# A change to a kernel

A Trainium2 kernel in raw Bass. Each change is traced through the code before it is run; then its result is given, and at the end why.

## The inputs

From the reference program:

~~~python
D_MODEL = 1024
BATCH = 1
SEQ = 256
DEPTH = 1
EPS = 1e-6
CONV_WIDTH = 4
MIX_WIDTH = 2 * D_MODEL
ATT_HEAD_DIM = 64
ATT_WIDTH = MIX_WIDTH // 4
ATT_HEADS = ATT_WIDTH // ATT_HEAD_DIM
Q_BLOCK = 128
SSD_HEAD_DIM = 64
SSD_WIDTH = MIX_WIDTH // 2
SSD_HEADS = SSD_WIDTH // SSD_HEAD_DIM
SSD_GROUPS = 2
SSD_STATE = 128
SSD_CHUNK = 128
SSD_CONV_DIM = SSD_WIDTH + 2 * SSD_GROUPS * SSD_STATE
DT_MIN = 0.001
DT_MAX = 0.1
LRU_WIDTH = MIX_WIDTH // 4
LRU_BLOCKS = 8
LRU_BLOCK_DIM = LRU_WIDTH // LRU_BLOCKS
LRU_C = 8.0
IN_SIZES = (ATT_WIDTH, ATT_WIDTH, ATT_WIDTH, ATT_WIDTH, ATT_HEADS,
            SSD_WIDTH, SSD_CONV_DIM, SSD_HEADS,
            LRU_WIDTH, LRU_WIDTH)
D_IN = sum(IN_SIZES)
DEPTH_2 = 2
MIX_WIDTH_2 = D_MODEL // 2
RET_HEAD_DIM = 128
RET_HEADS = MIX_WIDTH_2 // RET_HEAD_DIM
RET_CHUNK = 128
ROPE_BASE = 10000.0
RWKV_HEAD_DIM = 64
RWKV_HEADS = MIX_WIDTH_2 // RWKV_HEAD_DIM
DECAY_LORA = 64
AAA_LORA = 64
GATE_LORA = 128
CONV_WIDTH_2 = 3
N_GROUPS = 4
def setup_inputs(seed=0):
    out = dict(first_inputs(seed))
    for name, value in second_inputs(seed + 1).items():
        if name != "x":
            out[name + "_2"] = value
    return out
def setup_inputs(seed=0):
    import zlib
    import numpy as np
    out = dict(_drawn_inputs(seed))
    spreads = {}
    factors = {'q_norm_g': 7.177,
     'k_norm_g': 8.0,
     'ssd_conv_b': 2.712,
     'lru_b_a': 8.0,
     'lru_b_x': 8.0,
     'norm1_g_2': 4.027,
     'norm2_g_2': 4.43,
     'final_norm_g_2': 25.321,
     'b_ada_2': 3.425,
     'b_gate_2': 8.0,
     'ret_gn_g_2': 31.384,
     'rwkv_w_lora_2': 2.986,
     'rwkv_k_k_2': 200.0,
     'rwkv_k_a_2': 5.444,
     'rwkv_gn_g_2': 200.0,
     'b_router_group_2': 31.305,
     'b_router_expert_2': 21.041,
     'rwkv_w0_2': 3.062}
    for name, (base, spread) in spreads.items():
        noise = np.random.default_rng([zlib.crc32(name.encode()), seed]).standard_normal(out[name].shape)
        drawn = base * np.exp(spread * noise) if base else spread * noise
        out[name] = jnp.asarray(drawn.astype(out[name].dtype))
    for name, factor in factors.items():
        out[name] = (out[name] * factor).astype(out[name].dtype)
    return out
~~~

## The kernel

This version passes the check below. Parts that the changes do not touch are left out, as marked.

~~~python
import itertools
import math
from collections import namedtuple
from contextlib import ExitStack
import numpy as np
import concourse.bass as bass
from concourse import mybir
F32 = mybir.dt.float32
I32 = mybir.dt.int32
ALU = mybir.AluOpType
ACT = mybir.ActivationFunctionType
AX = mybir.AxisListType
P = 128
S = 256
NT = S // P
D = 1024
ND = D // P
EPS = 1e-6
LAYERS = 2
# ... lines 20 to 44 left out
N_E, N_G, FF = 32, 4, 512
# ... lines 46 to 50 left out
CHUNK = 64
# ... lines 52 to 54 left out
SLOTS = 3
SLAB = 4096
CAP = 32
QUAD = P // CAP
N_QUAD = N_E // QUAD
# ... lines 60 to 63 left out
def constants():
# ... lines 65 to 74 left out
    pair = lambda n: (r64 // (2 * n) == c64 // (2 * n)) & (r64 // n % 2 == 1) & (c64 // n % 2 == 0)
# ... lines 76 to 103 left out
    at, out = 0, {}
# ... lines 105 to 108 left out
def chain(eng, sem, past=0):
# ... lines 110 to 115 left out
class Core:
# ... lines 117 to 122 left out
    def const(self, name):
        at, n = self.columns[name]
        return self.consts[:, at:at + n]
    def clear(self, sems):
        self.nc.all_engine_barrier()
        numbers = [sem.num for sem in sems]
        assert numbers == list(range(numbers[0], numbers[0] + len(numbers)))
        self.nc.sync.sem_clear(range(numbers[0], numbers[-1] + 1))
        self.nc.all_engine_barrier()
        for sem in reversed(sems):
            self.nc.release_semaphore(sem)
# ... lines 134 to 143 left out
ADA_SLOTS, ADA_COLS, ADA_ROWS = 3, 1024, 2
# ... lines 145 to 150 left out
    at = [COL_XBC + X_W, COL_XBC, COL_XBC + 512, COL_ZX, COL_ZX + 512, COL_Q, COL_Q + A_W, COL_XL,
          COL_Q + 2 * A_W, COL_Q + 3 * A_W, COL_ZL]
# ... lines 153 to 166 left out
FIRST_SIGNALS = (
# ... lines 168 to 180 left out
class First:
    def __init__(self, k, sem):
        self.k, self.nc, self.sem = k, k.nc, sem
# ... lines 184 to 190 left out
        k, nc, sem = self.k, self.nc, self.sem
# ... lines 192 to 214 left out
        k, nc, sem = self.k, self.nc, self.sem
# ... lines 216 to 230 left out
    def take_sums(self, act, steps):
        k, nc, sem = self.k, self.nc, self.sem
        for kind, g in steps:
            if kind == "turn":
                act.wait_ge(sem.mods_turned, g + 1)
                nc.scalar.activation(k.mods[:, 8 * g:8 * g + 8].rearrange("p (i c) -> p c i", c=2),
                                     k.ps[:, 7, 0:8].rearrange("p (c i) -> p c i", i=4), ACT.Copy).then_inc(sem.mods_copied, 1)
            else:
                act.wait_ge(sem.ada_summed, g + 1)
                nc.scalar.activation(k.ada_rows[:, :], k.ps[:, 7, 0:256], ACT.Copy).then_inc(sem.ada_stored, 1)
    def scale(self, dve, rows):
        k, nc, sem = self.k, self.nc, self.sem
        while self.rows < rows:
            n = self.rows
            g, j, p = n // ND, n % ND, n // ADA_ROWS
            if n % ADA_ROWS == 0:
                dve.wait_ge(sem.ada_loaded[p % ADA_SLOTS], 16 * (p // ADA_SLOTS + 1))
            if n == 0:
                dve.wait_ge(sem.c_done, 1)
            acc, w, c = k.ada_sum[:, g % 2, :], k.ada_ring[:, p % ADA_SLOTS, j % ADA_ROWS, :], k.c_silu[:, j:j + 1]
            if j:
                dve.wait_ge(sem.ada_step, n)
                ins = nc.vector.scalar_tensor_tensor(acc, w, c, acc, ALU.mult, ALU.add)
            else:
                if g >= 2:
                    dve.wait_ge(sem.ada_summed, g - 1)
                ins = nc.vector.tensor_scalar(acc, w, c, None, ALU.mult)
            ins.then_inc(sem.ada_step, 1)
            self.rows += 1
    def store(self, act, tiles):
        k, nc, sem = self.k, self.nc, self.sem
        while self.taken < tiles:
# ... lines 263 to 286 left out
            nc.scalar.activation(out, src, ACT.Copy).then_inc(sem.stored, 1)
            self.taken += 1
def first_loads(k, f, block):
    nc, io, sem = k.nc, k.io, f.sem
    slabs = first_slabs(k)
    ada = io["w_ada_2"].rearrange("l g j p (r c) -> l g j p r c", r=ADA_ROWS)
    pieces = [ada[l, g, j] for l in range(LAYERS) for g in range(N_ADA // LAYERS) for j in range(ND // ADA_ROWS)]
    @block.sync
    def _(sp):
# ... lines 296 to 303 left out
        def slab(s):
# ... lines 305 to 309 left out
            sp.dma_start(k.ring[:, s % SLOTS, :].rearrange("p (k c) -> p k c", k=n), slabs[s]).then_inc(sem.ring_loaded[s % SLOTS], 16)
# ... lines 311 to 323 left out
        sp.dma_start(k.pos[:, :], io["positions_2"][0].rearrange("(o s) -> o s", o=1).broadcast_to([P, S])).then_inc(sem.rows_loaded, 16)
# ... lines 325 to 336 left out
    nc, io, sem = k.nc, k.io, f.sem
# ... lines 338 to 344 left out
    at, cols, loads = ND, {"norm": k.cols[:, 0:ND]}, []
    for name, r, src in parts:
        cols[name] = k.cols[:, at:at + r]
# ... lines 348 to 350 left out
    f.cols, f.n_rows, f.row_loads = cols, at, loads
# ... lines 352 to 381 left out
def first_norm(k, f, block):
    nc, io, sem = k.nc, k.io, f.sem
    gain = k.cols[:, 0:ND]
    @block.scalar
    def _(act):
# ... lines 387 to 401 left out
        nc.scalar.activation(k.x_rstd[:, :], k.x_rstd[:, :], ACT.Ln, bias=k.eps[:, 0:1], scale=1.0 / D).then_inc(sem.rstd_ln, 1)
        act.wait_ge(sem.rstd_ln, 1)
        nc.scalar.activation(k.x_rstd[:, :], k.x_rstd[:, :], ACT.Exp, scale=-0.5).then_inc(sem.rstd_done, 1)
        act.wait_ge(sem.gain_copied, 1)
        for j in range(1, ND, 2):
            act.wait_ge(sem.u_turned, j + 1)
            nc.scalar.activation(k.u_in[:, j, :], k.ps[:, j, 0:S], ACT.Copy, scale=gain[:, j:j + 1]).then_inc(sem.u_right, 1)
    @block.tensor
    def _(pe):
        pe.wait_ge(sem.ident_loaded, 16)
        pe.wait_ge(sem.norm_loaded, 16)
        nc.tensor.transpose(k.ps[:, 7, 0:ND], k.rows[0:ND, :], k.const("ident")[0:ND, 0:ND]).then_inc(sem.gain_turned, 1)
# ... lines 414 to 421 left out
    def _(dve):
        dve.wait_ge(sem.gain_turned, 1)
        nc.vector.tensor_copy(gain, k.ps[:, 7, 0:ND]).then_inc(sem.gain_copied, 1)
        dve.wait_ge(sem.rstd_done, 1)
        for t in range(NT):
            ins = nc.vector.tensor_scalar(k.diag[:, t, :], k.const("ident"), k.x_rstd[:, t:t + 1], None, ALU.mult)
        ins.then_inc(sem.diag_done, 1)
        dve.wait_ge(sem.gain_copied, 1)
        for j in range(0, ND, 2):
            dve.wait_ge(sem.u_turned, j + 1)
            nc.vector.tensor_scalar(k.u_in[:, j, :], k.ps[:, j, 0:S], gain[:, j:j + 1], None, ALU.mult).then_inc(sem.u_left, 1)
def rotation_tables(k, f, dve):
    nc, sem = k.nc, f.sem
# ... lines 435 to 458 left out
def ssd_inputs(k, f, block):
    nc, io, sem, cols = k.nc, k.io, f.sem, f.cols
# ... lines 461 to 463 left out
    def _(pe):
# ... lines 465 to 468 left out
        nc.tensor.transpose(k.ps[:, 2, 0:n], k.rows[0:n, :], k.const("ident")[0:n, 0:n]).then_inc(sem.rows_turned, 1)
# ... lines 470 to 475 left out
            nc.tensor.transpose(k.ps[:, 2, i * 32:(i + 1) * 32], src, k.const("ident")[0:32, 0:32])
# ... lines 477 to 487 left out
            ins = nc.tensor.transpose(k.ps[:, 5, g * P:(g + 1) * P], xc[:, N_X + g, 0:P], k.const("ident"))
# ... lines 489 to 502 left out
    def _(act):
        f.store(act, 1)
        act.wait_ge(sem.sp_neg, 1)
        nc.scalar.activation(k.soft[0:ROW_F + A_H, 1, :], k.soft[0:ROW_F + A_H, 1, :], ACT.Exp).then_inc(sem.sp_exp, 1)
        act.wait_ge(sem.small_loaded, 64)
        nc.scalar.activation(k.row_p[0:X_H, 3:4], k.row_p[0:X_H, 3:4], ACT.Exp).then_inc(sem.rate_exp, 1)
# ... lines 509 to 520 left out
        nc.scalar.activation(k.lru_small[:, 1, :], k.lru_small[:, 1, :], ACT.Exp).then_inc(sem.lru_exp, 1)
        act.wait_ge(sem.sums_spread, 16)
        for i in range(2):
            nc.scalar.activation(k.grow[HALVES[i], :, :], k.cs_wide[HALVES[i], i::2, P:S], ACT.Exp).then_inc(sem.grow_done, 1)
# ... lines 525 to 602 left out
def ssd_scan(k, f, block):
    nc, io, sem, cols = k.nc, k.io, f.sem, f.cols
# ... lines 605 to 607 left out
    square, rstd = k.ssd_square, k.ssd_rstd
    @block.tensor
    def _(pe):
# ... lines 611 to 634 left out
        for g in range(X_G):
            f.fill(pe, (24, 26)[g])
            pe.wait_ge(sem.squared, g + 1)
# ... lines 638 to 641 left out
    def _(act):
# ... lines 643 to 649 left out
        nc.scalar.activation(k.state[:, :, :], k.ps[:, 2:4, :], ACT.Copy).then_inc(sem.state_copied, 1)
# ... lines 651 to 667 left out
        for g in range(X_G):
            act.wait_ge(sem.gated, g + 1)
            nc.scalar.activation(square[:, g, :, :], z[:, 4 * g:4 * g + 4, :], ACT.Square).then_inc(sem.squared, 1)
            f.store(act, (24, 26)[g])
        nc.scalar.preload_act_table_set("natural_log_exp_and_others")
        for g in range(X_G):
            act.wait_ge(sem.summed, g + 1)
            nc.scalar.activation(rstd[:, g, :], k.ps[:, (4, 6)[g], 0:S], ACT.Ln, bias=k.eps[:, 0:1]).then_inc(sem.ssd_ln, 1)
            act.wait_ge(sem.ssd_ln, g + 1)
            nc.scalar.activation(rstd[:, g, :], rstd[:, g, :], ACT.Exp, scale=-0.5).then_inc(sem.ssd_rstd, 1)
    @block.vector
    def _(dve):
# ... lines 680 to 697 left out
        for r in range(N_X):
# ... lines 699 to 701 left out
            pair = k.cb[:, r // 4 * NT:r // 4 * NT + NT, :].rearrange("p (o c) l -> p o c l", o=1).broadcast_to([P, 2, NT, P])
            nc.vector.tensor_tensor(lm[:, r % 2, :, :, :], lm[:, r % 2, :, :, :], pair, ALU.mult).then_inc(sem.masked, 1)
# ... lines 704 to 723 left out
def attention(k, f, block):
    nc, sem, cols = k.nc, f.sem, f.cols
# ... lines 726 to 737 left out
    def _(pe):
# ... lines 739 to 760 left out
        def turn_probs(j):
            pe.wait_ge(sem.scaled, j + 1)
# ... lines 763 to 767 left out
                    ins = nc.tensor.transpose(k.ps[:, 4 + i, b * P:(b + 1) * P], probs[:, j % 2, i, b * P:(b + 1) * P], k.const("ident"))
            ins.then_inc(sem.turned, 1)
# ... lines 770 to 791 left out
    def _(act):
        f.store(act, T_XL)
        act.wait_ge(sem.stored, T_XL)
        for n, src in enumerate((kk, q)):
            nc.scalar.activation(k.qk_square[:, n, :], flat(src), ACT.Square).then_inc(sem.qk_squared, 1)
            f.store(act, (30, 32)[n])
        for n in range(2):
            act.wait_ge(sem.qk_summed, n + 1)
            sq = k.qk_square[:, n, :]
            nc.scalar.activation(sq.rearrange("p (b s) -> p b s", b=2), k.ps[:, 2 + 2 * n:4 + 2 * n, :], ACT.Ln,
                                 bias=k.eps[:, 0:1]).then_inc(sem.qk_ln, 1)
            act.wait_ge(sem.qk_ln, n + 1)
            nc.scalar.activation(sq, sq, ACT.Exp, scale=-0.5).then_inc(sem.qk_rstd, 1)
        f.store(act, T_V)
        for j in range(N_A + 2):
            if j < N_A:
                for i in range(2):
                    act.wait_ge(sem.peak_done, 2 * j + i + 1)
                    for t, a, b in SPANS:
                        nc.scalar.activation(probs[:, j % 2, i, a:b], probs[:, j % 2, i, a:b], ACT.Exp, bias=k.peak[:, j, i, t:t + 1],
                                             accum_out=k.total[:, j, i, t:t + 1]).then_inc(sem.probs_done, 1)
            if 1 <= j <= N_A:
                act.wait_ge(sem.turned, j)
                if j >= 3:
                    act.wait_ge(sem.out_done, j - 2)
                nc.scalar.activation(probs_t[:, (j - 1) % 2, 1, :], k.ps[:, 5, 0:3 * P], ACT.Copy).then_inc(sem.copied_right, 1)
            f.store(act, done(j))
    @block.vector
    def _(dve):
        step = chain(dve, sem.peak_chain)
        step(nc.vector.tensor_scalar(cols["q_norm"], cols["q_norm"], A_D ** -0.5, None, ALU.mult))
        for n, (t, gain) in enumerate(((kk, "k_norm"), (q, "q_norm"))):
            dve.wait_ge(sem.qk_rstd, n + 1)
            nc.vector.scalar_tensor_tensor(flat(t), flat(t), cols[gain], k.qk_square[:, n, :], ALU.mult, ALU.mult).then_inc(sem.qk_ready, 1)
        f.scale(dve, 52)
        for j in range(N_A + 2):
# ... lines 828 to 838 left out
            if 1 <= j <= N_A:
                dve.wait_ge(sem.turned, j)
# ... lines 841 to 846 left out
            if j < N_A:
# ... lines 848 to 852 left out
                ins.then_inc(sem.scaled, 1)
# ... lines 854 to 856 left out
    nc, sem, cols = k.nc, f.sem, f.cols
# ... lines 858 to 871 left out
    nc, sem = k.nc, f.sem
# ... lines 873 to 875 left out
        ins = nc.tensor.transpose(k.ps[:, 1, g * P:g * P + n], k.layer_rows[0:n, g, :], k.const("ident")[0:n, 0:n])
    ins.then_inc(sem.layer_rows_turned, 1)
def modulation(k, f, dve):
    nc, sem = k.nc, f.sem
# ... lines 880 to 882 left out
        ins = nc.vector.tensor_copy(k.layer_cols[:, g * P:g * P + n], k.ps[:, 1, g * P:g * P + n])
    step(ins)
    dve.wait_ge(sem.mods_copied, N_ADA)
    for l, cols in enumerate(k.cols_2):
# ... lines 887 to 889 left out
        for n, name in enumerate(("norm1", "norm2")):
            scale = mod[:, (3 * n + 1) * ND:(3 * n + 2) * ND]
            ins = nc.vector.scalar_tensor_tensor(scale, scale, 1.0, cols[name], ALU.add, ALU.mult)
    step(ins)
def lru_and_out(k, f, block):
    nc, io, sem, cols = k.nc, k.io, f.sem, f.cols
# ... lines 896 to 936 left out
    def _(act):
# ... lines 938 to 951 left out
        nc.scalar.activation(a[:, :, :], r[:, :, :], ACT.Exp, scale=-1.0).then_inc(sem.a_done, 1)
# ... lines 953 to 956 left out
        for b in (1, 3):
            act.wait_ge(sem.x_summed, b + 1)
            nc.scalar.activation(k.x[:, 2 * b:2 * b + 2, :].rearrange("p j s -> p (j s)"), k.ps[:, 3 + b, :], ACT.Copy)
    @block.vector
    def _(dve):
# ... lines 962 to 967 left out
        f.scale(dve, 86)
# ... lines 969 to 977 left out
        f.scale(dve, 91)
# ... lines 979 to 982 left out
        f.scale(dve, 96)
# ... lines 984 to 994 left out
def first_memory(k):
    base = (k.nc.sbuf_base + 31) // 32 * 32
    end = [0]
    def at(name, kb, shape, dt=F32):
        end[0] = max(end[0], kb + math.prod(shape) / 256)
        return k.nc.alloc_sbuf_tensor_at(name, [P, *shape], dt, offset=base + int(kb * 1024))
    k.u_in, k.mix = at("u", 0, [ND, S]), at("mix", 8, [MIX // P, S])
    k.ada_ring, k.ada_sum = at("ada_ring", 24, [ADA_SLOTS, ADA_ROWS, ADA_COLS]), at("ada_sum", 48, [2, ADA_COLS])
    k.x_junk = at("x_squares", 8, [NT, D])
# ... lines 1004 to 1006 left out
    k.ada_rows, k.rows, k.cols = at("ada_rows", 57.5, [256]), at("rows", 58.5, [P]), at("cols", 59, [P])
# ... lines 1008 to 1014 left out
    k.layer_rows, k.pos = at("layer_rows", 67.75, [LAYERS * 2, P]), at("positions", 117.25, [S], I32)
# ... lines 1016 to 1026 left out
    k.qk_square = at("qk_square", 109.25, [2, D])
# ... lines 1028 to 1035 left out
def first_block(k):
    nc = k.nc
    first_memory(k)
    one = [nc.alloc_semaphore(name=n) for n in FIRST_SIGNALS]
    ring = [nc.alloc_semaphore(name=f"ring{i}_loaded") for i in range(SLOTS)]
    ada = [nc.alloc_semaphore(name=f"ada{i}_loaded") for i in range(ADA_SLOTS)]
    f = First(k, FirstSignals(*one, ring, ada))
    with nc.Block() as block:
        first_params(k, f, block)
        first_loads(k, f, block)
        first_norm(k, f, block)
        ssd_inputs(k, f, block)
# ... lines 1048 to 1054 stand in the diff
def expert_rows(io, l, g, part, first=0, count=4):
    rows = io[("w_exp_gate_2", "w_exp_up_2", "w_exp_down_2")[g % 3]][l, part, g // 3, :, first:first + count, :, :]
    return rows.rearrange("p j e c -> p (j e c)")
def half_place(k, i):
    return k.slots[:, i % PLACES, :]
# ... lines 1060 to 1071 left out
def mix_slabs_2(k, l):
# ... lines 1073 to 1076 left out
    for n in BRANCHES:
        slabs += [w_gate[l, :, :, n * D + i * 512:n * D + (i + 1) * 512] for i in range(2)]
# ... lines 1079 to 1101 left out
def turn(nc, k, out, src, half, by="ident_64"):
    return nc.tensor.matmul(out, src, k.const(by)[half, :], start=True, stop=True)
class Layer:
    def __init__(self, k, l, sems):
        self.k, self.l, self.nc = k, l, k.nc
        self.sem = sems
        self.past = Past(*(n * l for n in SIGNALS.values()))
        self.made = self.taken = 0
    def slab(self, i, cols):
        n = SLAB // cols if cols > 2 * P else ND
        return self.k.ring[:, (self.l * N_MIX + i) % SLOTS, 0:n * cols].rearrange("p (k c) -> p k c", k=n)
# ... lines 1113 to 1145 left out
    def store(self, act, place):
        k, nc = self.k, self.nc
        for t in range(N_RW + self.taken, FILLS[place] // ND):
# ... lines 1149 to 1151 left out
            if i < 8:
                ins = nc.scalar.activation(k.p_ret[:, i, :], src, ACT.Copy)
            elif i < 10:
                ins = nc.scalar.activation(k.v_ret[:, i - 8, :], k.ps[:, IN_BANK[t], :], ACT.Copy)
# ... lines 1156 to 1174 left out
                 ("final", ND, tile_rows(io["final_norm_g_2"]))]
        at, place = 2 * P * l, {}
# ... lines 1177 to 1184 left out
    k.cols_2 = where
    return loads, used
def layer_loads(k, y, block):
    l, sem, past, io = y.l, y.sem, y.past, k.io
    slabs = mix_slabs_2(k, l)
    @block.sync
    def _(sp):
# ... lines 1192 to 1229 left out
        if l:
            sp.wait_ge(sem.sums_done, past.sums_done)
# ... lines 1232 to 1262 left out
def norm_in(k, y, block):
    nc, sem, past = k.nc, y.sem, y.past
    mod = k.mod[:, y.l, :]
    @block.scalar
    def _(act):
# ... lines 1268 to 1270 left out
        act.wait_ge(sem.mean_done, past.mean_done + 1)
        nc.scalar.activation(k.rstd[:, :], k.ps[:, 2, 0:S], ACT.Ln, bias=k.eps[:, 0:1]).then_inc(sem.ln_done, 1)
        act.wait_ge(sem.ln_done, past.ln_done + 1)
        nc.scalar.activation(k.rstd[:, :], k.rstd[:, :], ACT.Exp, scale=-0.5).then_inc(sem.rstd_done, 1)
        for j in range(ND):
            act.wait_ge(sem.scaled, past.scaled + j + 1)
            nc.scalar.activation(k.h[:, j, :], k.h[:, j, :], ACT.Identity, bias=mod[:, j:j + 1]).then_inc(sem.h_ready, 1)
# ... lines 1278 to 1285 left out
    def _(dve):
        if y.l == 0:
            router_weights(k, y, dve)
        dve.wait_ge(sem.rstd_done, past.rstd_done + 1)
        for j in range(ND):
            nc.vector.scalar_tensor_tensor(k.h[:, j, :], k.x[:, j, :], mod[:, ND + j:ND + j + 1], k.rstd[:, :],
                                           ALU.mult, ALU.mult).then_inc(sem.scaled, 1)
        if y.l == 0:
            router_constants(k, y, dve)
def router_weights(k, y, dve):
    sem = y.sem
# ... lines 1297 to 1301 left out
        ins = dve.tensor_tensor(k.w_shift[:, l, :, :], k.w_router[:, l, :, :], by_row(mod[:, 0:ND], N_G + N_E), ALU.mult)
    ins.then_inc(sem.shift_ready, 1)
    dve.wait_ge(sem.shift_ready, 1)
    for l in range(LAYERS):
        gain = k.mod[:, l, 4 * ND:5 * ND]
        dve.tensor_tensor(k.w_router[:, l, :, :], k.w_router[:, l, :, :], by_row(gain, N_G + N_E), ALU.mult)
def router_products(k, y, pe):
    sem = y.sem
# ... lines 1310 to 1315 left out
    at = k.columns["by_8"][0] + P - P // ND
    for j in range(ND):
        ins = pe.matmul(rows, k.consts[:, at - P // ND * j:at - P // ND * j + P], spread[:, :, j, :], start=False,
                        stop=j == ND - 1, skip_group_check=True)
    ins.then_inc(sem.shift_done, 1)
def router_constants(k, y, dve):
    sem = y.sem
# ... lines 1323 to 1327 left out
def keep_busy(k, pe, bank, n):
    for _ in range(n):
        pe.matmul(k.ps[:, bank, 0:S], k.const("mean_d"), k.consts[:, 0:S], start=True, stop=True)
def squares(k, y, act):
    sem, past = y.sem, y.past
    for i in range(ND // 2):
        js = slice(2 * i, 2 * i + 2)
        if y.l:
            act.wait_ge(sem.x_updated, past.x_updated - ND + 2 * i + 2)
        act.activation(k.h[:, js, :], k.x[:, js, :], ACT.Square).then_inc(sem.squared, 1)
def mean_of_squares(k, y, pe):
    sem, past = y.sem, y.past
    for j in range(ND):
        if j % 2 == 0:
            pe.wait_ge(sem.squared, past.squared + j // 2 + 1)
        ins = pe.matmul(k.ps[:, 2, 0:S], k.const("mean_d"), k.h[:, j, :], start=j == 0, stop=j == ND - 1)
    ins.then_inc(sem.mean_done, 1)
def rwkv_inputs(k, y, block):
    nc, sem, past, cols = k.nc, y.sem, y.past, k.cols_2[y.l]
# ... lines 1347 to 1393 left out
    def _(act):
# ... lines 1395 to 1415 left out
        nc.scalar.activation(e[:, :, :], kh[:, :, :], ACT.Square).then_inc(sem.kk_sq, 1)
        keep(6)
        act.wait_ge(sem.g_done, past.g_done + 1)
        nc.scalar.activation(k.rwkv_gate[:, :, :], two(4), ACT.Copy).then_inc(sem.g_stored, 1)
        keep(7)
        act.wait_ge(sem.kk_clamped, past.kk_clamped + 1)
        nc.scalar.activation(e[:, :, :], e[:, :, :], ACT.Ln).then_inc(sem.kk_ln, 1)
        act.wait_ge(sem.kk_ln, past.kk_ln + 1)
        nc.scalar.activation(e[:, :, :], e[:, :, :], ACT.Exp, scale=-0.5).then_inc(sem.kk_rstd, 1)
# ... lines 1425 to 1427 left out
        nc.scalar.activation(e[:, :, :], dm[:, :, :], ACT.Exp, scale=-LW_SCALE).then_inc(sem.exps, 1)
        keep(10)
        act.wait_ge(sem.used, past.used + 2)
        nc.scalar.activation(e[:, :, :], dm[:, :, :], ACT.Exp, scale=LW_SCALE).then_inc(sem.exps, 1)
# ... lines 1432 to 1434 left out
        nc.scalar.activation(e[:, :, :], dm[:, :, :], ACT.Exp, scale=LW_SCALE).then_inc(sem.exps, 1)
        nc.scalar.activation(k.chunk_ends[:, :, :], k.chunk_ends[:, :, :], ACT.Exp, scale=LW_SCALE).then_inc(sem.ends_ready, 1)
# ... lines 1437 to 1455 left out
        at = chunks(cs[:, :, :])
# ... lines 1457 to 1501 left out
def rwkv_chunks(k, y, block):
    nc, sem, past = k.nc, y.sem, y.past
# ... lines 1504 to 1634 left out
    def _(act):
# ... lines 1636 to 1640 left out
        nc.scalar.activation(kb_tok[:, :, 2, :, :].rearrange("p n j d -> p n (j d)"), k.ps[:, 6:8, 0:N_M * CHUNK],
                             ACT.Copy).then_inc(sem.kb_stored, 1)
        y.store(act, "base")
        act.wait_ge(sem.base_back, past.base_back + 1)
        place(nc.scalar.activation, 1, ACT.Copy, scale=k.const("in_half_32")[:, 1:2]).then_inc(sem.base_placed, 1)
        for n in range(len(LEVELS)):
            for g in range(2):
                act.wait_ge(sem.z_done, past.z_done + 2 * n + g + 1)
                nc.scalar.activation(z[:, 2 * g:2 * g + 2, :, :].rearrange("p c j s -> p c (j s)"),
                                     k.ps[:, 2:4, 0:N_M * CHUNK], ACT.Copy).then_inc(sem.z_stored, 1)
# ... lines 1651 to 1677 left out
    def _(dve):
# ... lines 1679 to 1689 left out
        diag, turned, neg, x = k.base_diag, k.base_turned, k.base_neg, k.base_inv
# ... lines 1691 to 1702 left out
        nc.vector.tensor_scalar(neg[:, :, :], turned[:, :, 0:BASE], k.const("neg_half_16")[:, 0:1], None, ALU.mult).then_inc(sem.base_chain, 1)
# ... lines 1704 to 1714 left out
        while n < BASE:
            tops = range(0, BASE, 2 * n)
            for left in (True, False):
                for a in tops:
                    old, new = slice(a, a + n), slice(a + n, a + 2 * n)
                    part = half[:, a * n // 2:a * n // 2 + n * n].rearrange("p (i j) -> p i j", i=n)
                    if left:
                        one = neg[:, old, new].rearrange("p k (i o) -> p i o k", o=1)
                        two = x[:, old, old].rearrange("p k (o j) -> p o j k", o=1)
                    else:
                        one = x[:, new, new].rearrange("p i (o k) -> p i o k", o=1)
# ... lines 1726 to 1760 left out
        for c in range(NC):
# ... lines 1762 to 1764 left out
            if c < NC - 1:
                dve.wait_ge(sem.s_done, past.s_done + c + 1)
                scale = k.chunk_ends[:, c, :].rearrange("p (b i o) -> p b i o", b=2, o=1).broadcast_to([P, 2, 2, CHUNK])
# ... lines 1768 to 1770 left out
def rwkv_norm(k, y, block):
    nc, sem, past, cols = k.nc, y.sem, y.past, k.cols_2[y.l]
# ... lines 1773 to 1775 left out
    rstd = k.gram[:, 1, :, :, :, :].rearrange("p a b c d -> p (a b c d)")
# ... lines 1777 to 1787 left out
    def _(act):
        act.wait_ge(sem.y_stored, past.y_stored + NC)
        nc.scalar.activation(sq, y2, ACT.Square).then_inc(sem.rw_squared, 1)
        y.store(act, "mean")
        act.wait_ge(sem.rw_var, past.rw_var + 1)
        nc.scalar.activation(banks(rstd), k.ps[:, 4:6, :], ACT.Ln, bias=k.eps[:, 2:3]).then_inc(sem.rw_ln, 1)
        act.wait_ge(sem.rw_ln, past.rw_ln + 1)
        nc.scalar.activation(rstd, rstd, ACT.Exp, scale=-0.5).then_inc(sem.rw_rstd, 1)
# ... lines 1796 to 1808 left out
def retention(k, y, block):
    nc, sem, past, cols = k.nc, y.sem, y.past, k.cols_2[y.l]
    rot, tmp, sc, p = k.rot, k.rot_tmp, k.ret_scores, k.p_ret
    rows, sq, rstd = tmp[:, 0:4, :], tmp[:, 4:8, :], rot[:, 0:4, :]
# ... lines 1813 to 1843 left out
    def _(act):
# ... lines 1845 to 1847 left out
        nc.scalar.activation(banks(sq), k.ps[:, 2:4, :], ACT.Square).then_inc(sem.ret_squared, 1)
        y.store(act, "ret_out")
        act.wait_ge(sem.ret_var, past.ret_var + 1)
        nc.scalar.activation(banks(rstd), k.ps[:, 6:8, :], ACT.Ln, bias=k.eps[:, 1:2]).then_inc(sem.ret_ln, 1)
        act.wait_ge(sem.ret_ln, past.ret_ln + 1)
        nc.scalar.activation(rstd, rstd, ACT.Exp, scale=-0.5).then_inc(sem.ret_rstd, 1)
# ... lines 1854 to 1859 left out
    def _(dve):
# ... lines 1861 to 1873 left out
        nc.vector.tensor_tensor(v, v, k.v_mean[:, :, :].broadcast_to([P, NT * R_H, P]), ALU.subtract).then_inc(sem.ret_centred, 1)
        dve.wait_ge(sem.scores_done, past.scores_done + 1)
        at = k.columns["decay_0"][0]
# ... lines 1877 to 1881 left out
        nc.vector.tensor_tensor(banks(rows), k.ps[:, 2:4, :], banks(rstd), ALU.mult).then_inc(sem.ret_scaled, 1)
# ... lines 1883 to 1904 left out
def merge(k, y, block):
    nc, sem, past, cols = k.nc, y.sem, y.past, k.cols_2[y.l]
# ... lines 1907 to 1965 left out
    def _(act):
        for n in range(3):
            for j in range(ND):
# ... lines 1969 to 1974 left out
                nc.scalar.activation(gates[:, j, :], k.ps[:, t % 4, 0:S], ACT.Sigmoid,
                                     bias=cols["b_gate"][:, b:b + 1]).then_inc(sem.gate_stored, 1)
        nc.scalar.preload_act_table_set("natural_log_exp_and_others")
        for b in range(2):
            act.wait_ge(sem.x_turned, past.x_turned + b + 1)
            for t in range(NT):
                ins = nc.scalar.activation(k.squares[:, b, t, :], k.ps[:, 4 + 2 * t + b, :], ACT.Square,
                                           accum_out=k.square_sums[:, b, t:t + 1])
        ins.then_inc(sem.token_sums, 1)
        act.wait_ge(sem.token_sum, past.token_sum + 1)
        nc.scalar.activation(k.token_rstd[:, :], k.token_rstd[:, :], ACT.Ln, bias=k.eps[:, 0:1], scale=1.0 / D
                             ).then_inc(sem.ln_done, 1)
        act.wait_ge(sem.ln_done, past.ln_done + 2)
        nc.scalar.activation(k.token_rstd[:, :], k.token_rstd[:, :], ACT.Exp, scale=-0.5).then_inc(sem.rstd_done, 1)
# ... lines 1989 to 2033 left out
def rest_products(k, y, pe):
    nc, sem, past, rest = k.nc, y.sem, y.past, y.sem.rest[y.l]
    h2, gu = k.h2, k.rest_gu
    loaded = (rest.gate_loaded, rest.up_loaded, rest.down_loaded)
    with overflow(k, y, pe):
        pe.wait_ge(sem.rows_left, past.rows_left + N_QUAD)
        pe.wait_ge(sem.rows_right, past.rows_right + N_QUAD)
        for t in range(NT):
            ins = nc.tensor.transpose(k.ps[:, 0, t * P:(t + 1) * P], k.rest[:, t, :], k.const("ident"))
# ... lines 2043 to 2076 left out
def rest_sums(k, y, dve):
    nc, rest = k.nc, y.sem.rest[y.l]
    h2, wide, gate, gu = k.h2, k.rest_wide, k.rest_gate, k.rest_gu
    shift, gain = k.row_mod[:, y.l, 0, :], k.row_mod[:, y.l, 1, :]
# ... lines 2081 to 2101 left out
def add_experts(k, y, block):
    nc, sem, past = k.nc, y.sem, y.past
    gain = k.mod[:, y.l, 5 * ND:6 * ND]
    @block.vector
    def _(dve):
        for j in range(ND):
            dve.wait_ge(sem.sums_done, past.sums_done + j // 2 + 1)
            nc.vector.scalar_tensor_tensor(k.x[:, j, :], k.ps[:, 4 + j // 2, j % 2 * S:(j % 2 + 1) * S],
                                           gain[:, j:j + 1], k.x[:, j, :], ALU.mult, ALU.add).then_inc(sem.x_updated, 1)
def router(k, y, block):
    nc, sem, past = k.nc, y.sem, y.past
# ... lines 2113 to 2124 left out
        both = mask[:, :, :].rearrange("p t e -> p (t e)")
# ... lines 2126 to 2134 left out
    def _(act):
        act.wait_ge(sem.rstd_done, past.rstd_done + 2)
        for b in range(2):
            for t in range(NT):
                c = slice(b * 512 // ND, (b + 1) * 512 // ND)
                ins = nc.scalar.activation(h2_tok[:, t, :, c],
                                           k.ps[:, 4 + 2 * t + b, :].rearrange("p (c j) -> p j c", j=ND), ACT.Copy,
                                           scale=k.token_rstd[:, t:t + 1])
        ins.then_inc(sem.tokens_copied, 1)
    @block.vector
    def _(dve):
# ... lines 2146 to 2155 left out
        dve.wait_ge(sem.rstd_done, past.rstd_done + 2)
# ... lines 2157 to 2181 left out
def choose(k, y, dve, q):
    es = slice(q * QUAD, (q + 1) * QUAD)
    slot = k.const("iota").rearrange("p (o c) -> p o c", o=1).broadcast_to([P, QUAD, CAP])
    for t in range(NT):
        number = k.rank[:, t, es].rearrange("p (e o) -> p e o", o=1).broadcast_to([P, QUAD, CAP])
        ins = dve.tensor_tensor(k.pick[:, q % 2, t, :, :], slot, number, ALU.is_equal)
    ins.then_inc(y.sem.picked, 1)
def router_rest(k, y, dve):
    nc, sem, past = k.nc, y.sem, y.past
# ... lines 2191 to 2193 left out
    wide = lambda a, n: a[:, :, :].broadcast_to([P, NT, n])
    choose(k, y, dve, 1)
    dve.wait_ge(sem.grp_out, past.grp_out + 1)
    step(nc.vector.tensor_reduce(prob[:, :, :], grp_exp[:, :, :], AX.X, ALU.add))
# ... lines 2198 to 2209 left out
def experts(k, y, block):
    nc, sem, past, l = k.nc, y.sem, y.past, y.l
# ... lines 2212 to 2215 left out
    shift, gain = k.row_mod[:, l, 0, :], k.row_mod[:, l, 1, :]
    @block.tensor
    def _(pe):
        def gather(q):
            pe.wait_ge(sem.picked, past.picked + q + 1)
            for b, left in enumerate((sem.rows_left, sem.rows_right)):
# ... lines 2222 to 2231 left out
        def step_of_four(bank, left, half, at, j, last):
            rows = half[:, j * STEPS:(j + 1) * STEPS].rearrange("p (e c) -> p e c", e=QUAD)
            for i in range(QUAD):
                r = slice(i * CAP, (i + 1) * CAP)
                ins = nc.tensor.matmul(k.ps[r, bank, :], left[:, at + j, r], rows[:, i, :], start=at + j == 0,
                                       stop=last and j == 3)
            return ins
        def four(bank, left, half, at, last):
            for j in range(4):
                ins = step_of_four(bank, left, half, at, j, last)
            return ins
        def turn_weights(q):
            pe.wait_ge(sem.weighted, past.weighted + q + 1)
            pe.wait_ge(sem.rows_left, past.rows_left + min(q + 2, N_QUAD))
            for t in range(NT):
                ins = nc.tensor.transpose(k.ps[:, 2, t * P:(t + 1) * P], picks[:, q % 2, t, :], k.const("ident"))
            ins.then_inc(sem.scatter_turned, 1)
        def scatter_rows(q, tiles):
            for j in tiles:
                if j % 4 == 0:
                    pe.wait_ge(sem.y_rows_stored, past.y_rows_stored + 2 * q + j // 4 + 1)
                ins = nc.tensor.matmul(k.ps[:, 4 + j // 2, j % 2 * S:(j % 2 + 1) * S], y_rows[:, j, :],
                                       scatter[:, q % 2, :], start=q == 0 and j % 2 == 0, stop=q == N_QUAD - 1,
                                       skip_group_check=True)
                if q == N_QUAD - 1 and j % 2 == 1:
                    ins.then_inc(sem.sums_done, 1)
# ... lines 2258 to 2260 left out
        for q in range(N_QUAD):
            if q == N_QUAD - 1:
# ... lines 2263 to 2266 left out
            for half, ready in enumerate((sem.rows_left, sem.rows_right)):
# ... lines 2268 to 2277 left out
            for half in range(2):
                loaded(3 * q + 1, half)
                four(1, rows[:, q % 2, :, :], halves[1][half], 4 * half, half == 1).then_inc(sem.halves_used, 1)
            if q + 1 < N_QUAD:
# ... lines 2282 to 2291 stand in the diff
            four(1, gu_t, halves[2][0], 0, True).then_inc(sem.halves_used, 1)
            if q < N_QUAD - 1:
                loaded(3 * q + 2, 1)
                four(0, gu_t, halves[2][1], 0, True).then_inc(sem.halves_used, 1)
                pe.wait_ge(sem.scatter_ready, past.scatter_ready + q + 1)
                scatter_rows(q, range(ND)).then_inc(sem.scattered, 1)
            else:
                pe.wait_ge(sem.last_steps_loaded[0][l], 16)
                for j in range(4):
                    if j >= 2:
                        pe.wait_ge(sem.last_steps_loaded[j - 1][l], 16)
                    ins = step_of_four(0, gu_t, halves[2][1], 0, j, True)
                    if j == 0:
# ... lines 2305 to 2310 stand in the diff
        def take_rows(q):
            act.wait_ge(sem.gathered, past.gathered + 2 * q + 2)
            for j in range(4, ND):
                ins = nc.scalar.activation(rows[:, q % 2, j, :], k.ps[:, 3, j % 4 * P:(j % 4 + 1) * P], ACT.Identity,
                                           bias=shift[:, j:j + 1], scale=gain[:, j:j + 1])
# ... lines 2316 to 2318 left out
        nc.scalar.activation(k.grp_exp[:, :, :], k.grp_exp[:, :, :], ACT.Exp).then_inc(sem.grp_out, 1)
        act.wait_ge(sem.exp_in, past.exp_in + 1)
        nc.scalar.activation(k.top[2][:, :, :], k.top[2][:, :, :], ACT.Exp).then_inc(sem.exp_out, 1)
        out = y_rows[:, :, :].rearrange("p j c -> p (j c)")
        for q in range(N_QUAD):
            if q == N_QUAD - 1:
                rest_activations(k, y, act)
            act.wait_ge(sem.halves_used, past.halves_used + 6 * q + 2)
            if q:
                act.wait_ge(sem.gu_turned, past.gu_turned + q)
# ... lines 2329 to 2334 stand in the diff
            if q:
                act.wait_ge(sem.scattered, past.scattered + q)
            nc.scalar.activation(out[:, 0:512], k.ps[:, 1, :], ACT.Copy).then_inc(sem.y_rows_stored, 1)
            act.wait_ge(sem.halves_used, past.halves_used + 6 * q + 6)
            nc.scalar.activation(out[:, 512:D], k.ps[:, 0, :], ACT.Copy).then_inc(sem.y_rows_stored, 1)
    @block.vector
    def _(dve):
        def take_rows(q):
            dve.wait_ge(sem.gathered, past.gathered + 2 * q + 1)
            for j in range(4):
                ins = nc.vector.tensor_scalar(rows[:, q % 2, j, :], k.ps[:, 2, j * P:(j + 1) * P], gain[:, j:j + 1],
                                              shift[:, j:j + 1], ALU.mult, ALU.add)
            ins.then_inc(sem.rows_left, 1)
        def weigh(q):
            es = slice(q * QUAD, (q + 1) * QUAD)
            for t in range(NT):
                by = k.weight[:, t, es].rearrange("p (e o) -> p e o", o=1).broadcast_to([P, QUAD, CAP])
# ... lines 2352 to 2356 left out
        for q in range(N_QUAD):
            if q == N_QUAD - 1:
# ... lines 2359 to 2362 left out
            if q + 1 < N_QUAD:
# ... lines 2364 to 2371 left out
            if q >= 2:
                dve.wait_ge(sem.scattered, past.scattered + q - 1)
            nc.vector.tensor_copy(scatter[:, q % 2, :], k.ps[:, 2, 0:S]).then_inc(sem.scatter_ready, 1)
            if q + 2 < N_QUAD:
                choose(k, y, dve, q + 2)
def memory_map(k):
    base = (k.nc.sbuf_base + 31) // 32 * 32
    def at(name, kb, shape, dt=F32):
        return k.nc.alloc_sbuf_tensor_at(name, [P, *shape], dt, offset=base + int(kb * 1024))
# ... lines 2381 to 2405 left out
    k.gates, k.merged = at("gates", 20, [ND, S]), at("merged", 28, [ND, S])
    k.h2, k.h2_tok = at("h2", 102, [ND, S]), at("h2_tok", 8, [NT, ND, P])
    k.pick, k.scatter = at("pick", 3.5, [2, NT, QUAD, CAP]), at("scatter", 26, [2, S])
    k.gathered = at("gathered", 16, [2, ND, P])
    k.gu = at("gate_up_rows", 5.5, [FF])
# ... lines 2411 to 2416 stand in the diff
    for n, name in enumerate(("hit", "mask", "rank", "weight")):
        k.router_small.append(at(name, small + 1.5 + n / 4, [NT, N_E]))
    k.hit, k.mask, k.rank, k.weight = k.router_small
    k.chosen = [at(f"chosen{i}", small + 2.5 + i / 4, [NT, N_E]) for i in range(2)]
    k.top = [at(f"top{i}", small + 3 + i / 32, [NT, 1]) for i in range(3)]
# ... lines 2422 to 2424 left out
    k.squares = at("squares", 20, [2, NT, 512])
    k.square_sums, k.token_rstd = at("square_sums", 7.5, [2, NT]), at("token_rstd", 7.5 + 1 / 32, [NT])
    k.w_shift, k.spread_mod = at("w_shift", 36, [LAYERS, ND, N_G + N_E]), at("spread_mod", 40, [LAYERS, 2 * ND, ND])
# ... lines 2428 to 2430 left out
SIGNALS = dict(
    squared=4, mean_done=1, ln_done=2, rstd_done=2, scaled=8, h_ready=8, lora_loaded=48, tile_done=40, shifted=14,
# ... lines 2433 to 2435 left out
    base_back=1, base_placed=2, block_ready=2, gram_done=4, gram_masked=4, kb_turned=1, kb_stored=1, z_done=4, z_stored=4,
    upd_done=4, level_done=4, x_done=4, x_stored=4, u_done=4, u_stored=4, s_done=3, s_stored=3, y_done=4,
    y_stored=4, rw_squared=1, rw_var=1, rw_ln=1, rw_rstd=1, rw_chain=2, rwkv_ready=1,
    rotated=1, scores_done=1, decayed=1, out_done=1, ret_centred=1,
    ret_squared=1, ret_var=1, ret_ln=1, ret_rstd=1, ret_chain=7, ret_scaled=1, ret_ready=1, zeros=2, conv_ready=1,
# ... lines 2441 to 2447 stand in the diff
Past = namedtuple("Past", SIGNALS)
Rest = namedtuple("Rest", "saved gate_loaded up_loaded down_loaded products activations sums")
def kept(k):
    k.sin, k.cos = k.sb("sin", [P, S]), k.sb("cos", [P, S])
    k.mod = k.sb("mod", [P, LAYERS, 6 * ND])
    k.keep = k.sb("one_less_mu", [P, LAYERS, N_K])
    k.layer_cols = k.sb("layer_cols", [P, LAYERS * 2 * P])
    k.lora = k.sb("lora", [P, 2 * MW])
    k.wa_lora, k.g_lora = k.lora[:, 0:MW], k.lora[:, MW:]
    k.w_router = k.sb("w_router", [P, LAYERS, ND, N_G + N_E])
    k.b_router = k.sb("b_router", [P, LAYERS, N_G + N_E])
    k.row_mod = k.sb("row_mod", [P, LAYERS, 2, ND])
# ... lines 2460 to 2462 left out
def second_block(k):
# ... lines 2464 to 2466 left out
    sems = Signals(*(nc.alloc_semaphore(name=n) for n in SIGNALS),
                   [[nc.alloc_semaphore(name=f"expert_half_place{i}_loaded_layer{l}") for l in range(LAYERS)]
                    for i in range(PLACES)],
                   [[nc.alloc_semaphore(name=f"expert_last_steps{i}_loaded_layer{l}") for l in range(LAYERS)]
                    for i in range(3)],
                   [Rest(*(nc.alloc_semaphore(name=f"rest_{n}_layer{l}") for n in Rest._fields))
                    for l in range(LAYERS)])
    with nc.Block() as block:
        for l in range(LAYERS):
            y = Layer(k, l, sems)
# ... lines 2477 to 2479 left out
            rwkv_chunks(k, y, block)
            rwkv_norm(k, y, block)
            retention(k, y, block)
            merge(k, y, block)
# ... lines 2484 to 2524 stand in the diff
            for t, copied in enumerate((sem.final_left, sem.final_right)):
                sp.wait_ge(copied, b + 1)
                sp.dma_start(io["out"][0, t * P:(t + 1) * P, cols(b)], k.y_tok[:, t, cols(b)]).then_inc(sem.final_stored, 16)
        sp.wait_ge(sem.final_stored, 16 * 2 * NT)
def program(nc, io):
    with ExitStack() as ctx:
# ... lines 2531 to 2533 left out
        k.eps = k.sb("eps", [P, 3])
        k.ones = k.sb("ones", [P, S])
        k.x = k.sb("x", [P, ND, S])
        k.mods = k.sb("mods", [P, LAYERS * 6 * ND])
        k.rstd = k.sb("rstd", [P, S])
        k.ps = ctx.enter_context(nc.psum_tensor("ps", [P, 8, 512], F32))
        kept(k)
        k.ring = nc.alloc_sbuf_tensor_at("ring", [P, SLOTS, SLAB], F32, offset=(nc.sbuf_base + 31) // 32 * 32 + RING_AT)
# ... lines 2542 to 2551 left out
def kernel(**inputs):
# ... lines 2553 to 2558 left out
    a = arrays["w_ada_2"].reshape(LAYERS, P, ND // ADA_ROWS, ADA_ROWS, N_ADA // LAYERS, ADA_COLS)
    arrays["w_ada_2"] = np.ascontiguousarray(a.transpose(0, 4, 2, 1, 3, 5)).reshape(
        LAYERS, N_ADA // LAYERS, ND // ADA_ROWS, P, ADA_ROWS * ADA_COLS)
    for name in ("w_exp_gate_2", "w_exp_up_2"):
        a = arrays[name].reshape(LAYERS, N_QUAD, QUAD, P, 2, 4, FF)
        arrays[name] = np.ascontiguousarray(a.transpose(0, 4, 1, 3, 5, 2, 6))
    a = arrays["w_exp_down_2"].reshape(LAYERS, N_QUAD, QUAD, P, N_F, 2, D // 2)
# ... lines 2566 to 2568 left out
    io["out"] = nc.dram_tensor("out", (1, S, D), F32, kind="ExternalOutput").ap()
# ... lines 2570 to 2575 left out
~~~

## The check

Each version is built for the chip and then run in the instruction-level simulator with its race detector on. The run must end, and the outputs must be finite and agree with the reference within bounds. A version can fail by a data race, a semaphore race, a deadlock, NaN or inf, wrong values, a read of memory that it has not written, or a refusal by the build. The simulator fills memory that was never written with NaN and refuses most reads of bytes that still belong to an earlier tile. The race detector takes semaphore waits and drains, with what follows from them, as order. Queue order serves between TensorE's matmuls and transposes, except in the row-tile case below; on another engine it does not order a compute instruction's write after an earlier compute instruction's read, whatever the distance. It also counts as data races, when nothing orders them, two engines on one PSUM bank and 32-partition quadrant, reads included; two matmuls from different row tiles of one tiling mode into one bank and quadrant; and two Pool instructions in which different Q7 cores both read or both write the same 16 partitions, the cores being counted from each operand's start partition. A wait on an engine's compute instruction covers its earlier compute instructions. Most reads of SBUF or PSUM bytes last written under another tensor's name are refused, padding included.

## Change 1, to the kernel above

~~~diff
--- before.py
+++ after.py
@@ -1048,7 +1048,7 @@
         ssd_scan(k, f, block)
         attention(k, f, block)
         lru_and_out(k, f, block)
-    k.clear(one + ring)
+    k.clear(one + ring + ada)
 N_GROUPS = 3 * N_QUAD
 N_HALVES = 2 * N_GROUPS
 STEPS = QUAD * SLAB // 8
@@ -2282,10 +2282,15 @@
                 if q:
                     pe.wait_ge(sem.scatter_ready, past.scatter_ready + q)
                 gather(q + 1)
+            last = q == N_QUAD - 1 and l == LAYERS - 1
+            if last:
+                final_spread(k, y, pe)
             pe.wait_ge(sem.gu_done, past.gu_done + q + 1)
             for f in range(N_F):
                 ins = nc.tensor.transpose(k.ps[:, 0, f * P:(f + 1) * P], gu_cols[:, f, :], k.const("ident"))
             ins.then_inc(sem.gu_turned, 1)
+            if last:
+                pe.wait_ge(sem.final_gain, 2)
             turn_weights(q)
             pe.wait_ge(sem.gu_t_ready, past.gu_t_ready + q + 1)
             loaded(3 * q + 2, 0)
@@ -2305,6 +2310,9 @@
                         pe.wait_ge(sem.scatter_ready, past.scatter_ready + q + 1)
                         scatter_rows(q, range(4))
                 ins.then_inc(sem.halves_used, 1)
+                if l == LAYERS - 1:
+                    for pair in range(2):
+                        final_turns(k, y, pe, pair)
                 scatter_rows(q, range(4, ND))
     @block.scalar
     def _(act):
@@ -2329,6 +2337,10 @@
             nc.scalar.activation(gu[:, :], k.ps[:, 0, :], ACT.Silu).then_inc(sem.act_done, 1)
             if q == N_QUAD - 1:
                 nc.scalar.preload_act_table_set("natural_log_exp_and_others")
+            if q == N_QUAD - 1 and y.l == LAYERS - 1:
+                act.wait_ge(sem.final_gain, 1)
+                nc.scalar.activation(k.final_gain[:, :].rearrange("p (b c) -> p b c", b=2), k.ps[:, 2:4, :], ACT.Copy
+                                     ).then_inc(sem.final_gain, 1)
             if q + 1 < N_QUAD:
                 take_rows(q + 1)
             act.wait_ge(sem.halves_used, past.halves_used + 6 * q + 5)
@@ -2411,6 +2423,8 @@
     k.gu_t = at("gate_up_turned", 24, [N_F, P])
     k.y_rows = k.lora[:, :].rearrange("p (j c) -> p j c", c=P)
     k.y_tok = at("y_tok", 8, [NT, D])
+    k.final_gain, k.final_junk = at("final_gain", 16, [D]), at("final_squares", 0, [2, NT, 512])
+    k.final_rstd, k.final_sums = at("final_rstd", 20, [NT]), at("final_sums", 20 + 1 / 32, [NT, 3])
     small = 0
     k.logits = at("logits", small, [NT, N_G + N_E])
     k.rest = at("rest", small + 0.5, [NT, P])
@@ -2441,7 +2455,7 @@
     gate_done=24, gate_stored=24, product_done=24, product_used=24, merge_chain=16, w_o_done=8, x_added=8,
     logits_done=1, grp_in=1, grp_out=1, exp_in=1, exp_out=1, scatter_ready=8, router_chain=21,
     gathered=16, halves_used=48, first_steps_used=2, act_done=8, gu_done=8, gu_turned=8, gu_t_ready=8, y_rows_stored=16,
-    scattered=7, sums_done=4, x_updated=8, final_turned=0, final_left=0, final_right=0, final_stored=0,
+    scattered=7, sums_done=4, x_updated=8, final_gain=0, final_scaled=0, final_turned=0, final_left=0, final_right=0, final_stored=0,
     shift_ready=0, shift_done=0, x_turned=2, token_sums=1, token_sum=1, tokens_copied=1, mask_ready=1, ranks_done=1,
     picked=8, weights_ready=1, scatter_turned=8, rows_left=8, rows_right=8, weight_chain=10, weighted=8)
 Signals = namedtuple("Signals", [*SIGNALS, "half_loaded", "last_steps_loaded", "rest"])
@@ -2484,41 +2498,58 @@
             router(k, y, block)
             experts(k, y, block)
             add_experts(k, y, block)
-        finish(k, Layer(k, LAYERS, sems), block)
+        finish(k, y, block)
+def final_spread(k, y, pe):
+    gain = k.cols_2[0]["final"]
+    for j in range(ND):
+        ins = pe.matmul(k.ps[:, 2 + j // 4, j % 4 * P:(j % 4 + 1) * P], gain[:, j:j + 1].broadcast_to([P, P]), k.const("ident"),
+                        start=True, stop=True)
+    ins.then_inc(y.sem.final_gain, 1)
+def final_turns(k, y, pe, pair):
+    pe.wait_ge(y.sem.x_updated, y.past.x_updated + 2 * pair + 2)
+    for j in (2 * pair, 2 * pair + 1):
+        for t in range(NT):
+            ins = pe.transpose(k.ps[:, 2 + j // 4 * 2 + t, j % 4 * P:(j % 4 + 1) * P], k.x[:, j, t * P:(t + 1) * P], k.const("ident"))
+    ins.then_inc(y.sem.final_turned, 1)
 def finish(k, y, block):
     nc, io, sem, past = k.nc, k.io, y.sem, y.past
-    gain = k.cols_2[0]["final"]
     cols = lambda b: slice(b * 512, (b + 1) * 512)
+    turned = lambda b, t: k.ps[:, 2 + 2 * b + t, :]
     @block.scalar
     def _(act):
-        squares(k, y, act)
-        act.wait_ge(sem.mean_done, past.mean_done + 1)
-        nc.scalar.activation(k.rstd[:, :], k.ps[:, 2, 0:S], ACT.Ln, bias=k.eps[:, 0:1]).then_inc(sem.ln_done, 1)
-        act.wait_ge(sem.ln_done, past.ln_done + 1)
-        nc.scalar.activation(k.rstd[:, :], k.rstd[:, :], ACT.Exp, scale=-0.5).then_inc(sem.rstd_done, 1)
+        for n, (pairs, b, c) in enumerate(((2, 0, slice(0, 512)), (3, 1, slice(0, 256)), (4, 1, slice(256, 512)))):
+            act.wait_ge(sem.final_turned, pairs)
+            for t in range(NT):
+                nc.scalar.activation(k.final_junk[:, n % 2, t, c], turned(b, t)[:, c], ACT.Square,
+                                     accum_out=k.final_sums[:, t, n:n + 1]).then_inc(sem.squared, 1)
+        act.wait_ge(sem.mean_done, past.mean_done + 2)
+        nc.scalar.activation(k.final_rstd[:, :], k.final_rstd[:, :], ACT.Ln, bias=k.eps[:, 0:1], scale=1.0 / D).then_inc(sem.ln_done, 1)
+        act.wait_ge(sem.ln_done, past.ln_done + 3)
+        nc.scalar.activation(k.final_rstd[:, :], k.final_rstd[:, :], ACT.Exp, scale=-0.5).then_inc(sem.rstd_done, 1)
+        act.wait_ge(sem.rstd_done, past.rstd_done + 3)
+        act.wait_ge(sem.final_scaled, 4)
         for b in range(2):
-            act.wait_ge(sem.final_turned, b + 1)
-            nc.scalar.activation(k.y_tok[:, 1, cols(b)], k.ps[:, 6 + b, :], ACT.Copy).then_inc(sem.final_right, 1)
+            out = k.y_tok[:, 1, cols(b)]
+            nc.scalar.activation(out, out, ACT.Copy, scale=k.final_rstd[:, 1:2]).then_inc(sem.final_right, 1)
     @block.tensor
     def _(pe):
-        mean_of_squares(k, y, pe)
-        keep_busy(k, pe, 1, 6)
-        for j in range(ND):
-            pe.wait_ge(sem.scaled, past.scaled + j + 1)
-            for t in range(NT):
-                ins = nc.tensor.transpose(k.ps[:, 4 + 2 * t + j // 4, j % 4 * P:(j % 4 + 1) * P],
-                                          k.h[:, j, t * P:(t + 1) * P], k.const("ident"))
-            if j % 4 == 3:
-                ins.then_inc(sem.final_turned, 1)
+        for pair in (2, 3):
+            final_turns(k, y, pe, pair)
     @block.vector
     def _(dve):
-        dve.wait_ge(sem.rstd_done, past.rstd_done + 1)
-        for j in range(ND):
-            nc.vector.scalar_tensor_tensor(k.h[:, j, :], k.x[:, j, :], gain[:, j:j + 1], k.rstd[:, :],
-                                           ALU.mult, ALU.mult).then_inc(sem.scaled, 1)
+        def scale(b, t):
+            dve.wait_ge(sem.final_turned, 2 * b + 2)
+            nc.vector.tensor_tensor(k.y_tok[:, t, cols(b)], turned(b, t), k.final_gain[:, cols(b)], ALU.mult
+                                    ).then_inc(sem.final_scaled, 1)
+        for b, t in ((0, 0), (0, 1), (1, 0), (1, 1)):
+            scale(b, t)
+        dve.wait_ge(sem.squared, past.squared + ND // 2 + 3 * NT)
+        nc.vector.tensor_reduce(k.final_rstd[:, :], k.final_sums[:, :, :], AX.X, ALU.add).then_inc(sem.mean_done, 1)
+        dve.wait_ge(sem.rstd_done, past.rstd_done + 3)
+        dve.wait_ge(sem.final_scaled, 4)
         for b in range(2):
-            dve.wait_ge(sem.final_turned, b + 1)
-            nc.vector.tensor_copy(k.y_tok[:, 0, cols(b)], k.ps[:, 4 + b, :]).then_inc(sem.final_left, 1)
+            out = k.y_tok[:, 0, cols(b)]
+            nc.vector.tensor_scalar(out, out, k.final_rstd[:, 0:1], None, ALU.mult).then_inc(sem.final_left, 1)
     @block.sync
     def _(sp):
         for b in range(2):
~~~

### Trace

1. Hunks in order.
- `k.clear(one + ring + ada)`: three more semaphores are cleared and released.
- `experts`, PE, q=7 of layer 1: `final_spread` (banks 2, 3), `final_gain` +1, a wait for `final_gain` 2 before `turn_weights`, and `final_turns` pairs 0 and 1 before `scatter_rows(q, range(4, ND))`.
- `experts`, ACT: wait `final_gain` 1, copy banks 2:4 to `k.final_gain`, +1.
- Memory: `final_gain` 16 to 20 KB, `final_junk` 0 to 8 KB, `final_rstd` at 20 KB, `final_sums` 32 bytes above it.
- `SIGNALS`: `final_gain=0`, `final_scaled=0`.
- `finish` now takes layer 1's `y`. ACT squares from PSUM, DVE scales from PSUM, PE turns pairs 2 and 3 into banks 4 and 5.

2. The clear. `one`, `ring` and `ada` are allocated in that order, so the contiguity assertion holds if numbers ascend. Is an ada DMA still in flight? `f.scale(dve, 96)` waits for every ada load, and `clear` starts with an all-engine barrier. Two new names are added and three are released, so the semaphore count does not grow in the second block.

3. Semaphore targets with l=1. `past.squared`=4, so the DVE target is 4+4+6=14. Layers give 8, and the three passes by two tiles give 6. Total 14. `mean_done`: two layers give 2, the reduce gives 3, and the target is 1+2=3. `ln_done`: 4 from the layers, target 2+3=5. `rstd_done`: target 2+3=5. `final_scaled` reaches 4 and `final_turned` reaches 4. All counts agree.

4. `final_spread`. The stationary operand is `gain[:, j:j+1]` broadcast to 128 columns and the moving one is the identity, so out[m, n] = gain[n, j]. That puts feature 128j+n at bank 2+j//4, column j%4*128+n. Each matmul starts and stops alone on its own columns, so clearing the bank's bits destroys nothing.
Are banks 2 and 3 free? At q=7 PE waits `rows_left` and `rows_right` for past+8, which follow the `take_rows(7)` reads on DVE and ACT. The q=6 scatter copy from bank 2 is covered by `pe.wait_ge(sem.scatter_ready, past.scatter_ready + q + 1)`. The bodies of the rest helpers are left out. On the printed lines the banks are free.

5. `final_gain` handshake. PE reaches `final_spread` without needing that copy. ACT has issued Silu and `act_done` before waiting for 1, so DVE can still give `gu_done`. ACT then raises 2, and PE waits for 2 before `turn_weights` writes bank 2. There is no cycle, and the two increments are ordered.
The copy writes 16 to 20 KB, which is `gathered[:, 0]`, the rows of q=6. ACT has passed `halves_used` 6*7+2, later than PE's q=6 matmuls on them. Rows of q=7 lie at 20 to 24 KB. Ordered.

6. `final_turns` inside experts. Pair 0 waits `x_updated` past+2. DVE's `add_experts` needs `sums_done` 1, given by `scatter_rows(q, range(4))` at j=1, issued earlier. Pair 1 needs 4, served by j=3's increment. No deadlock. DVE's q=7 `scatter` copy from bank 2 precedes those updates, so the writes to banks 2 and 3 are ordered after it.
Pairs 2 and 3 write banks 4 and 5. They wait for `x_updated` past+6 and past+8, while DVE's reads of banks 4 and 5 end at update 4. Ordered against DVE's `add_experts`.

7. SBUF aliases in `finish`. `final_junk` covers the router's small tensors, `pick` and `gu`. ACT writes it after `final_turned` 2, which follows DVE's `x_updated`, hence DVE's earlier reads, and PE's earlier reads. `final_sums` and `final_rstd` lie over `gathered[:, 1]`, whose PE reads precede the same signal. `y_tok` over `h2_tok` is likewise behind the turns. Every new tensor is written under its own name before it is read: `final_sums` columns 0, 1 and 2 for both t are all filled before the reduce.

8. `final_junk` slots by n: n=0 uses slot 0 columns 0:512, n=1 slot 1 columns 0:256, n=2 slot 0 columns 256:512. So n=2 rewrites bytes that n=0 wrote on ACT, with no wait between them on ACT's own work: `final_turned` 4 comes from PE, which does not wait for ACT's squares. Whether the detector counts this same-engine write pair is not stated for ACT; it remains a secondary suspicion.

9. PSUM sharing in `finish`. ACT, n=0: `act.wait_ge(sem.final_turned, 2)`, then Square of `turned(0, 0)`, bank 2, and `turned(0, 1)`, bank 3, all 128 partitions. DVE, `scale(0, 0)`: `dve.wait_ge(sem.final_turned, 2 * b + 2)` = 2, then `tensor_tensor` reading `turned(0, 0)`, bank 2; `scale(0, 1)` reads bank 3.
Does anything order ACT's read of bank 2 against DVE's? ACT's next wait on DVE is `mean_done`, after all its squares. DVE's first wait on ACT is `squared`, after all four scales. Both instructions are released by the same `final_turned` value. DVE must first finish `add_experts`, but that creates no edge to ACT's square, in either direction.
Both are reads, yet the Trainium skill's PSUM page says ScalarE and VectorE reads of one bank and quadrant collide, with wrong data and an error. The check counts reads included.

10. The same question for banks 4 and 5. ACT, n=1, starts at `final_turned` 3 and reads columns 0:256 of bank 4, then bank 5. PE's pair 3 waits only for `x_updated` past+8, then writes columns 256:512 of banks 4 and 5. It never waits for ACT. Disjoint columns do not help, since the guard must be by bank and quadrant. This is a second unordered pair. ACT n=2 and DVE `scale(1, t)`, both released by `final_turned` 4, form a third.

11. Remaining operands. `tensor_tensor` in `scale` has one PSUM input and one SBUF input, which is legal. The in-place final scales wait for `final_scaled` 4 and `rstd_done` 5. The Square table was already usable with the Ln/Exp set in `merge`. The arithmetic is correct: x times gain times (sum/D + eps)^-0.5 per token.

12. Weighing. No build refusal, stuck wait or wrong count was found. The unordered ACT and DVE reads of banks 2 and 3 exist on every schedule, as do the PE write and ACT read of banks 4 and 5; the junk overlap is only possible. The forecast is that the race detector reports a PSUM bank conflict in `finish`.

Verdict before the run: it fails with a data race (chance of passing: 4 in 100).

### Result

The version failed with a data race.

~~~text
PsumBankConflict: PSUM bank conflict (core 0): DVE READ(ps) and the earlier Activation READ(ps) both use PSUM bank 2, partitions 0-31, and nothing orders them: the earlier instruction is Activation instruction #570 and engine DVE is only synchronized with Activation instructions through #569.
Prior Instruction I-11141 : ACT Activation wait:S[final_turned]>=2 out=[dt.float32@final_squares_2414_set:[[2048, 128], [1, 512]], dt.float32@final_sums_2416_set:[[6, 128], [1, 1]]] in=[dt.float32@ps_set+1024:[[4096, 128], [1, 512]], 0, 1, 0] func=ActivationFunctionType.Square  update:S[squared]++1
Current Instruction I-11172 : DVE TensorTensor wait:S[final_turned]>=2 out=[dt.float32@y_tok_2412_set:[[2048, 128], [1, 512]]] in=[dt.float32@ps_set+1024:[[4096, 128], [1, 512]], dt.float32@final_gain_2413_set:[[1024, 128], [1, 512]]] op=AluOpType.mult  update:S[final_scaled]++1
~~~

## Trying a fix

Step 9 found it: Activation #570 is ACT's Square of `turned(0, 0)`, I-11172 is DVE's `scale(0, 0)`, both reading bank 2 on `final_turned` 2. The repair makes `scale` wait for `squared`, guards step 10's pairs likewise, and gives step 8's junk writes disjoint bytes.

~~~diff
--- before.py
+++ after.py
@@ -2521,5 +2521,5 @@
             act.wait_ge(sem.final_turned, pairs)
             for t in range(NT):
-                nc.scalar.activation(k.final_junk[:, n % 2, t, c], turned(b, t)[:, c], ACT.Square,
+                nc.scalar.activation(k.final_junk[:, b, t, c], turned(b, t)[:, c], ACT.Square,
                                      accum_out=k.final_sums[:, t, n:n + 1]).then_inc(sem.squared, 1)
         act.wait_ge(sem.mean_done, past.mean_done + 2)
@@ -2535,4 +2535,6 @@
     def _(pe):
         for pair in (2, 3):
+            if pair == 3:
+                pe.wait_ge(sem.squared, past.squared + ND // 2 + 2 * NT)
             final_turns(k, y, pe, pair)
     @block.vector
@@ -2540,4 +2542,5 @@
         def scale(b, t):
             dve.wait_ge(sem.final_turned, 2 * b + 2)
+            dve.wait_ge(sem.squared, past.squared + ND // 2 + 2 * NT * b + t + 1)
             nc.vector.tensor_tensor(k.y_tok[:, t, cols(b)], turned(b, t), k.final_gain[:, cols(b)], ALU.mult
                                     ).then_inc(sem.final_scaled, 1)
~~~

`squared` stands at 8 before `finish`. DVE waits for 9, 10, 13 and 14, the last square of each bank; PE waits for 12 before pair 3. ACT needs only `final_turned` 2 and 3 to reach 12, so no cycle forms. The junk writes become disjoint. The remaining risk is an alias resting on left-out memory lines, in instructions that the first message stopped short of; it is small beside the closed pairs. Chance of passing: 88 in 100.

The patched version passed the check.

The run confirms that the three edits together satisfy the check; none was tested alone, and the patched version was not run on a chip. The added waits cure the fault: each shared bank now has an edge between its users. They give up the overlap of ACT's n=1 squares with PE's pair 3, and of DVE's scales with the squares of the same bank. Whether the junk edit was needed is not shown.

## Why change 1 failed

The deciding rule is that two engines may not touch one PSUM bank and quadrant unordered, reads included. It stands in the check's text, and the Trainium skill's PSUM page states it for the chip.

Before the change `finish` kept the engines on separate banks: DVE copied from banks 4 and 5, ACT from 6 and 7, and the squares and scales read SBUF.

A chip would be exposed too: the page measured overlapping reads by these two engines as raising `PSUM_COLLISION`, mostly with wrong data. The failing version was not run on a chip.

The trace in hindsight. Step 9 decided it. Its remark that `add_experts` creates no edge to the square in either direction is too wide: the first four updates precede the square through `x_updated` and `final_turned`. They still leave the scale's read unordered.

Step 10's further pairs were real on the printed lines, though the message names only the first. The patched version orders both: pair 3 waits for `squared` 12, and the scales of banks 4 and 5 wait for 13 and 14.

Step 8's rewritten junk bytes remain unsettled; the patched version indexes the junk by `b`, so that the passes write disjoint bytes. Step 4 rested partly on the left-out rest helpers. Step 11's table remark rests on `merge`, which preloads `natural_log_exp_and_others` before its Square passes.

To carry over. When a reduction on ScalarE and a scaling on VectorE are both moved to read PSUM directly, check that a wait, or a chain of waits, orders their accesses wherever they share a bank and quadrant; a common wait on the TensorE producer orders neither read against the other.
